# A change to a kernel

A Trainium2 kernel in raw Bass. Each change is traced through the code before it is run; then its result is given, and at the end why.

## The inputs

From the reference program:

~~~python
D_MODEL = 1024
BATCH = 1
SEQ = 1024
DEPTH = 1
DEC_BATCH = 1
DEC_SEQ = 256
PAST_LEN = 128
ATTN_WIDTH = D_MODEL // 2
RWKV_WIDTH = D_MODEL - ATTN_WIDTH
ATTN_HEADS = 4
ATTN_QK_DIM = ATTN_WIDTH // (2 * ATTN_HEADS)
ATTN_V_DIM = 2 * ATTN_QK_DIM
RWKV_HEAD = 64
RWKV_HEADS = RWKV_WIDTH // RWKV_HEAD
DECAY_LORA = 32
AAA_LORA = 32
GATE_LORA = 96
ATTN_COLS = 3 * ATTN_WIDTH
RWKV_COLS = 3 * RWKV_WIDTH + 2 * DECAY_LORA + 2 * AAA_LORA + GATE_LORA
IN_COLS = ATTN_COLS + RWKV_COLS
RWKV_SPLITS = tuple(int(s) for s in np.cumsum([RWKV_WIDTH] * 3 + [DECAY_LORA] * 2 + [AAA_LORA] * 2 + [GATE_LORA])[:-1])
N_EXPERTS = 16
EXPERT_FF = 2 * D_MODEL
CAPACITY_FACTOR = 2
Q_BLOCK = 128
NORM_EPS = 1e-6
GN_EPS = 64e-5
kernel_name = 'hybrid_diffattn_rwkv7_ec_encoder'
_drawn_inputs = setup_inputs
def setup_inputs(seed: int = 0) -> dict:
    key = jax.random.key(seed)
    ks = jax.random.split(key, 32)
    nrm = lambda i, shape, s: jax.random.normal(ks[i], shape, jnp.float32) * s
    L = DEPTH
    return {
        'x_prompt': nrm(0, (BATCH, SEQ, D_MODEL), 1.0),
        'x_sample': nrm(1, (DEC_BATCH, DEC_SEQ, D_MODEL), 1.0),
        'norm1_g': 1.0 + nrm(2, (L, D_MODEL), 0.02),
        'w_in': nrm(3, (L, D_MODEL, IN_COLS), D_MODEL ** -0.5),
        'lambda_qk': nrm(4, (L, 4, ATTN_QK_DIM), 0.1),
        'subln_g': 1.0 + nrm(5, (L, ATTN_V_DIM), 0.02),
        'shift_mu': jax.random.uniform(ks[6], (L, 2, RWKV_COLS), jnp.float32, 0.0, 0.5),
        'w0': jax.random.uniform(ks[7], (L, 2, RWKV_WIDTH), jnp.float32, -6.0, -0.5),
        'w2': nrm(8, (L, 2, DECAY_LORA, RWKV_WIDTH), 0.1 * DECAY_LORA ** -0.5),
        'a0': nrm(9, (L, 2, RWKV_WIDTH), 0.1),
        'a2': nrm(10, (L, 2, AAA_LORA, RWKV_WIDTH), 0.1 * AAA_LORA ** -0.5),
        'g2': nrm(11, (L, GATE_LORA, RWKV_WIDTH), GATE_LORA ** -0.5),
        'k_k': 0.85 + nrm(12, (L, RWKV_WIDTH), 0.02),
        'k_a': 1.0 + nrm(13, (L, RWKV_WIDTH), 0.02),
        'r_k': nrm(14, (L, RWKV_HEADS, RWKV_HEAD), 0.1),
        'lnx_w': 1.0 + nrm(15, (L, RWKV_WIDTH), 0.02),
        'lnx_b': nrm(16, (L, RWKV_WIDTH), 0.02),
        'w_out': nrm(17, (L, D_MODEL, D_MODEL), D_MODEL ** -0.5),
        'norm2_g': 1.0 + nrm(18, (L, D_MODEL), 0.02),
        'w_router': nrm(19, (L, D_MODEL, N_EXPERTS), D_MODEL ** -0.5),
        'w_gate': nrm(20, (L, N_EXPERTS, D_MODEL, EXPERT_FF), D_MODEL ** -0.5),
        'w_up': nrm(21, (L, N_EXPERTS, D_MODEL, EXPERT_FF), D_MODEL ** -0.5),
        'w_down': nrm(22, (L, N_EXPERTS, EXPERT_FF, D_MODEL), EXPERT_FF ** -0.5),
        'final_g': 1.0 + nrm(23, (D_MODEL,), 0.02),
    }
def setup_inputs(seed=0):
    import zlib
    import numpy as np
    out = dict(_drawn_inputs(seed))
    spreads = {}
    factors = {'lambda_qk': 5.417,
     'subln_g': 3.793,
     'w2': 8.0,
     'a0': 3.12,
     'a2': 3.612,
     'k_k': 5.205,
     'k_a': 4.886,
     'lnx_w': 4.621,
     'lnx_b': 7.245,
     'norm2_g': 4.31,
     'final_g': 2.903}
    for name, (base, spread) in spreads.items():
        noise = np.random.default_rng([zlib.crc32(name.encode()), seed]).standard_normal(out[name].shape)
        drawn = base * np.exp(spread * noise) if base else spread * noise
        out[name] = __import__('jax').numpy.asarray(drawn.astype(out[name].dtype))
    for name, factor in factors.items():
        out[name] = (out[name] * factor).astype(out[name].dtype)
    return out
~~~

## The kernel

This version passes the check below. Parts that the changes do not touch are left out, as marked.

~~~python
import math
from contextlib import ExitStack
import concourse.bass as bass
from concourse import mybir
import numpy as np
P = 128
D = 1024
KD = D // P
T0, T1 = 1024, 256
NT = T0 + T1
NTT = NT // P
HEADS_A = 4
AW = 512
RW = 512
RT = RW // P
# ... lines 16 to 18 left out
ZT = 3 * RT + 2
C = 64
NE = 16
# ... lines 22 to 28 left out
CHUNKS = ((0, 512), (512, 512), (1024, 256))
F_R, F_K, F_V, F_KK, F_SIG, F_IC, F_BONUS, F_GATE = 0, 4, 8, 12, 16, 24, 32, 36
N_FEAT = 40
P_MU = 0
P_W0 = P_MU + 2 * ZT
P_A0 = P_W0 + 2 * RT
P_KK = P_A0 + 2 * RT
P_KA = P_KK + RT
P_RK = P_KA + RT
P_LW = P_RK + RT
P_LB = P_LW + RT
N_PAR = P_LB + RT
BIAS_W = T0 + T0 - P
def build(nc, tokens, gains, sub_g, w_in, lam_qk, par, w2, a2, g2, w_out, w_router,
# ... lines 43 to 49 left out
    feat = nc.dram_tensor("feat", (N_FEAT, P, NT), F32).ap()
    resid = nc.dram_tensor("resid", (NT, D), F32).ap()
    h2 = nc.dram_tensor("h2", (NT, D), F32).ap()
    with ExitStack() as ctx:
        def sb(name, shape, dt=F32):
            return ctx.enter_context(nc.sbuf_tensor(name, shape, dt))
        ident = sb("ident", [P, P])
        onesbd = sb("onesbd", [P, P])
# ... lines 58 to 60 left out
        pars = sb("pars", [P, N_PAR])
        muc = sb("muc", [P, ZT])
        cst = sb("cst", [P, 4])
# ... lines 64 to 69 left out
        def at(off, *dims):
            n = int(np.prod(dims))
            v = arena[:, off:off + n]
            if len(dims) == 1:
                return v
            if len(dims) == 2:
                return v.rearrange("p (a b) -> p a b", b=dims[1])
            if len(dims) == 3:
                return v.rearrange("p (a b c) -> p a b c", b=dims[1], c=dims[2])
            return v.rearrange("p (a b c d) -> p a b c d", b=dims[1], c=dims[2], d=dims[3])
        F16 = mybir.dt.float16
        W_SCALE = 256.0
        Q_SCALE = 0.125
        PRODUCTS = ((0, 0), (0, 1), (1, 0))
        A_, B_, C_, D_ = 0, 10240, 20480, 25600
        E_ = D_ + ZT * NT
        hT2 = at(A_, KD * NT).bitcast(F16).rearrange("p (w k n) -> p w k n", w=2, k=KD)
        qk = at(B_, KD, NT)
        vt = at(C_, NTT, AW)
        zt = at(D_, ZT, NT)
        wraw = [at(B_ + (KD - 2 + b) * NT, KD * P) for b in range(2)]
# ... lines 91 to 97 stand in the diff
        g1 = at(D_ + 5 * D, D)
        wv = at(D_ + 8 * D, KD * AW)
        wv2 = at(D_ + 8 * D + KD * AW, KD * AW).bitcast(F16).rearrange("p (w m) -> p w m", w=2)
        assert D_ + 8 * D + 2 * KD * AW <= E_
        ps = ctx.enter_context(nc.psum_tensor("ps", [P, 8 * 512], F32))
        carry = sb("carry", [P, 4])
        def bank(b, n=512):
            return ps[:, b * 512:b * 512 + n]
        sems = {}
        def sem(name):
            sems[name] = ctx.enter_context(nc.semaphore(name))
            return sems[name]
        consts_in = sem("consts_in")
        tables_in = sem("tables_in")
        eps_ready = sem("eps_ready")
        x_in = [sem(f"x_in{b}") for b in range(2)]
# ... lines 114 to 130 left out
        with nc.Block() as block:
            @block.sync
            def _(sp):
                sp.dma_start(ident[:, :], c_mask[:, 0:P]).then_inc(consts_in, 16)
                sp.dma_start(g1, gains[0:1, :].partition_broadcast(P)).then_inc(consts_in, 16)
                for b in range(2):
                    sp.dma_start(xt[:, b], tokens[b * P:(b + 1) * P, :]).then_inc(x_in[b], 16)
                sp.dma_start(pars[:, :], par).then_inc(consts_in, 16)
                sp.dma_start(wv.rearrange("p (k n) -> p k n", n=AW), w_in[:, 2 * AW:3 * AW].rearrange("(k p) n -> p k n", p=P)).then_inc(wv_in, 16)
                with sp.Fori(1, NTT // 2) as j:
                    for b in range(2):
                        sp.wait_ge(x_free[b], j)
                        sp.dma_start(xt[:, b], tokens[ds((2 * j + b) * P, P), :]).then_inc(x_in[b], 16)
# ... lines 144 to 146 left out
                sp.dma_start(onesbd[:, :], c_mask[:, P:2 * P]).then_inc(tables_in, 16)
                sp.dma_start(subg[:, :], sub_g.partition_broadcast(P)).then_inc(tables_in, 16)
                sp.dma_start(causal[:, :, :].rearrange("p a b -> p (a b)"),
                             c_mask[:, 2 * P:2 * P + 4 * C]).then_inc(tables_in, 16)
                sp.dma_start(lvl[:, :, :, :].rearrange("p a b c -> p (a b c)"),
                             c_mask[:, 2 * P + 4 * C:2 * P + (4 + 2 * len(LEVELS)) * C]).then_inc(tables_in, 16)
                sp.dma_start(lamr[:, 0:256], lam_qk.partition_broadcast(P)).then_inc(tables_in, 16)
# ... lines 154 to 174 left out
            def _(act):
                act.wait_ge(eps_ready, 1)
                def pair(j):
                    for b in range(2):
# ... lines 179 to 181 left out
                        act.activation(small[:, 2 + b:3 + b], small[:, b:b + 1], ACT.Sqrt,
                                       bias=cst[:, 0:1], scale=1.0 / D).then_inc(rms_ready, 1)
# ... lines 184 to 195 left out
                def weights_hi(n, b):
                    act.wait_ge(w_in_in[b], 16 * n + 16)
                    act.activation(wb2[:, b, 0], wraw[b], ACT.Copy, scale=W_SCALE).then_inc(w_in_hi, 1)
# ... lines 199 to 216 left out
                def keep_qk(j, b, more):
# ... lines 218 to 220 left out
                    act.activation(qk[:, 2 * j + b, :], ps[:, b * 2048:b * 2048 + NT], ACT.Copy,
                                   scale=(Q_SCALE if 2 * j + b < HEADS_A else 1.0) / W_SCALE).then_inc(proj_out, 1)
# ... lines 223 to 226 left out
            def _(v):
# ... lines 228 to 253 left out
                def weights_lo(j, b):
                    v.wait_ge(w_in_hi, 2 * j + b + 2)
                    v.scalar_tensor_tensor(wb2[:, b, 1], wraw[b], W_SCALE, wb2[:, b, 0],
                                           ALU.mult, ALU.subtract).then_inc(w_in_split, 1)
# ... lines 258 to 270 left out
                with v.Fori(0, ZT // 2) as j:
                    for b in range(2):
# ... lines 273 to 278 left out
                        for step in range(3):
                            for o, c, n in ((1, 0, T0), (T0 + 2, T0, T1)):
                                dst = zt[:, ds(2 * j + b, 1), c:c + n].rearrange("p a b -> p (a b)")
                                if step == 0:
                                    v.tensor_scalar(dst, zpad[:, b, o:o + n], small[:, 8:9], None, ALU.mult)
                                else:
                                    src = zpad[:, b, o - 1:o - 1 + n] if step == 1 else zpad[:, b, o + 1:o + 1 + n]
# ... lines 286 to 294 left out
            def _(pe):
# ... lines 296 to 325 left out
                def project(b):
                    for o, c in CHUNKS:
                        for k in range(KD):
                            for n, (w, x) in enumerate(PRODUCTS):
# ... lines 330 to 334 left out
                    pe.wait_ge(w_in_split, b + 2)
                    project(b)
                with pe.Fori(1, ZT // 2 + 4) as j:
                    for b in range(2):
# ... lines 339 to 446 stand in the diff
                                    lamr[:, 128 * n + 64:128 * n + 128], ALU.mult)
# ... lines 448 to 485 stand in the diff
                v.tensor_scalar(cst[:, 2:3], small[:, 20:21], -LAMBDA_INIT, None, ALU.add)
        bias = [at(E_ + 2 * KD * P, BIAS_W)] + [at(A_ + 4096 + h * BIAS_W, BIAS_W) for h in range(HEADS_A - 1)]
        assert 4096 + (HEADS_A - 1) * BIAS_W <= B_ - A_
        bias_in = sem("bias_in")
        more_bias_in = sem("more_bias_in")
        sc = at(D_ + 2 * NT, 2, 2, T0)
        pd = at(D_ + 2 * NT + 4 * T0, 2, T0)
        pdT = at(D_ + 2 * NT + 6 * T0, 2, KD, P)
        oraw = at(D_ + 2 * NT + 8 * T0, HEADS_A, NTT, P)
        ojunk = at(A_ + 2048, P)
        ostat = at(A_ + 2048 + P, 3, HEADS_A * NTT)
        NR = 5
# ... lines 498 to 512 left out
        with nc.Block() as block:
# ... lines 514 to 568 left out
            def _(act):
                def probs(u):
                    n = units[u][2]
                    for m in range(2):
                        act.wait_ge(scores_read, 2 * u + m + 1)
                        act.activation(sc[:, u % 2, m, 0:n], sc[:, u % 2, m, 0:n], ACT.Exp,
                                       bias=srow[:, u % NR, m:m + 1],
# ... lines 576 to 598 left out
                act.activation(ostat[:, 1], ostat[:, 0], ACT.Sqrt, bias=cst[:, 0:1],
                               scale=1.0 / P).then_inc(act_small, 1)
# ... lines 601 to 649 left out
        yacc = at(B_ + RT * NT, RT, NT)
# ... lines 651 to 738 left out
        with nc.Block() as block:
# ... lines 740 to 900 left out
            def _(v):
                def items(x):
# ... lines 903 to 942 left out
                def step(g):
# ... lines 944 to 968 left out
                    for c in range(2):
# ... lines 970 to 975 left out
                        for d in range(2):
# ... lines 977 to 980 left out
                            first = tokens_of(g, d) + place(d, c) * C
# ... lines 982 to 1004 left out
                    v.drain().then_inc(state_ready[d], 1)
                    blocks(0, d)
                v.wait_ge(zeroed, 1)
                for g in range(NG):
# ... lines 1009 to 1016 stand in the diff
        o8 = D_ + (KD + 2) * D
        x6 = at(o8, 2, D)
        ot2 = at(o8 + 2 * D, 2 * KD * P).bitcast(F16).rearrange("p (b x k n) -> p b x k n", b=2, x=2, k=KD)
        h6 = at(o8 + 4 * D, 2, D)
        hT6 = at(o8 + 6 * D, 2, KD, P)
        o9 = o8 + 8 * D
        wr = at(o9, KD, NE)
        g2n = at(o9 + KD * NE, D)
        junk6 = at(o9 + KD * NE + D, D)
        logit = at(o9 + KD * NE + 2 * D, NTT, NE)
# ... lines 1027 to 1116 stand in the diff
        ring = [at(A_ + n * WCH, WCH) for n in range(RING)]
        ot_ready = sem("ot_ready")
        out_psum = sem("out_psum")
        x2_ready = sem("x2_ready")
# ... lines 1121 to 1140 left out
        with nc.Block() as block:
            @block.sync
            def _(sp):
# ... lines 1144 to 1151 left out
                with sp.Fori(0, NTT // 2 - 1) as j:
                    for b in range(2):
                        store(j, b)
                        sp.wait_ge(x2_stored[b], 16 * j + 16)
                        sp.dma_start(x6[:, b], tokens[ds((2 * j + b + 2) * P, P), :]).then_inc(x6_in[b], 16)
# ... lines 1157 to 1162 left out
            def _(pool):
                with pool.Fori(0, NTT // 2) as j:
                    for b in range(2):
                        pool.wait_ge(out_psum, 2 * j + b + 1)
                        src = qk[:, :, ds((2 * j + b) * P, P)]
                        pool.tensor_copy(ot2[:, b, 0], src)
                        pool.drain()
                        pool.tensor_tensor(ot2[:, b, 1], src, ot2[:, b, 0], ALU.subtract).then_inc(ot_ready, 1)
# ... lines 1171 to 1177 stand in the diff
                            ins = pe.matmul(bank(2 * b + half), ot2[:, b, x, k],
                                            wo2[:, k, w, half * 512:(half + 1) * 512],
                                            start=(k == 0 and n == 0), stop=(k == KD - 1 and n == 2))
                    return ins
                def turn(t, b):
                    pe.wait_ge(h6_ready, t + 1)
                    for k in range(KD):
                        o = (4 + k // 4) * 512 + (k % 4) * P
                        ins = pe.transpose(ps[:, o:o + P], h6[:, b, k * P:(k + 1) * P], ident[:, :])
# ... lines 1187 to 1209 left out
                for t in range(NTT):
                    if t >= 2:
                        pe.wait_ge(affT_read, t - 1)
                    pe.transpose(ps[0:NE, (t % 2) * 512:(t % 2) * 512 + P], logit[:, t], ident[:, :]).then_inc(affT_psum, 1)
            @block.scalar
            def _(act):
                act.drain().then_inc(logit_read, 1)
                def root(t, b):
                    act.wait_ge(x2_ready, t + 1)
                    act.activation(junk6, x6[:, b], ACT.Square, accum_out=small[:, b:b + 1])
                    act.drain()
                    act.activation(small[:, 2 + b:3 + b], small[:, b:b + 1], ACT.Sqrt,
                                   bias=cst[:, 0:1], scale=1.0 / D).then_inc(rms6_ready, 1)
                def keep(t, b):
# ... lines 1224 to 1227 left out
                    act.copy(logit[:, ds(t, 1)].rearrange("p a b -> p (a b)"),
                             bank(6, NE)).then_inc(logit_read, 1)
                root(0, 0)
                with act.Fori(0, NTT // 2 - 1) as j:
                    for b in range(2):
                        keep(j * 2 + b, b)
                        root(j * 2 + (b + 1), 1 - b)
                keep(NTT - 2, 0)
                root(NTT - 1, 1)
# ... lines 1237 to 1240 left out
                for t in range(NTT):
                    act.wait_ge(affT_psum, t + 1)
                    act.copy(aff[:, t * P:(t + 1) * P],
                             ps[0:NE, (t % 2) * 512:(t % 2) * 512 + P]).then_inc(affT_read, 1)
            @block.vector
# ... lines 1246 to 1252 stand in the diff
                        v.wait_ge(x6_in[b], 16 * j + 16)
                        v.scalar_tensor_tensor(x6[:, b], ps[:, b * 1024:(b + 1) * 1024], 1.0 / W_SCALE,
                                               x6[:, b], ALU.mult, ALU.add).then_inc(x2_ready, 1)
                        v.wait_ge(rms6_ready, 2 * j + b + 1)
                        v.reciprocal(small[:, 4 + b:5 + b], small[:, 2 + b:3 + b])
                        v.drain()
                        v.wait_ge(h6_stored[b], 16 * j + 16)
                        v.scalar_tensor_tensor(h6[:, b], x6[:, b], small[:, 4 + b:5 + b], g2n,
                                               ALU.mult, ALU.mult).then_inc(h6_ready, 1)
# ... lines 1262 to 1292 left out
        NFT = FF // P
# ... lines 1294 to 1323 left out
        with nc.Block() as block:
# ... lines 1325 to 1367 left out
            def _(pe):
# ... lines 1369 to 1399 left out
                def down(e):
                    pe.wait_ge(y_gated, e + 1)
                    for c in range(8):
# ... lines 1403 to 1413 left out
                        for f in range(2):
                            n = 2 * c + f
                            for i, (pw, px) in enumerate(PASSES):
                                first, last = n == 0 and i == 0, n == NFT - 1 and i == 2
# ... lines 1418 to 1479 left out
            def _(v):
                def lo(k, e, pieces):
                    for q in pieces:
                        v.wait_ge(w_hi, NP * NK * e + (NP * k + q + 1))
                        v.scalar_tensor_tensor(split[k % SPLIT][:, WCH + q * PW:WCH + (q + 1) * PW],
                                               ring[k % RING][:, q * PW:(q + 1) * PW], W_SCALE,
                                               split[k % SPLIT][:, q * PW:(q + 1) * PW],
                                               ALU.mult, ALU.subtract).then_inc(w_split, 1)
# ... lines 1488 to 1500 left out
                def expert(e, last):
# ... lines 1502 to 1505 left out
                    for n in range(NFT):
# ... lines 1507 to 1514 left out
                        v.tensor_tensor(hid2[:, 1, n], h32[:, n % 2], hid2[:, 0, n], ALU.subtract).then_inc(hid_ready, 1)
# ... lines 1516 to 1557 left out
                    lo(k, 0, range(NP))
                with again(v, 0, NE - 1) as e:
                    expert(e, False)
                expert(NE - 1, True)
# ... lines 1562 to 1568 stand in the diff
        with nc.Block() as block:
            @block.sync
# ... lines 1571 to 1579 stand in the diff
                sp.wait_ge(out_stored, 16 * NTT)
# ... lines 1581 to 1594 stand in the diff
                    v.drain()
                    v.scalar_tensor_tensor(xf[:, t], xf[:, t], small[:, 32 + t:33 + t], gf,
                                           ALU.mult, ALU.mult).then_inc(yf_ready, 1)
def masks():
# ... lines 1599 to 1603 left out
        before = row < col if d == 0 else row > col
        cols += [before, before | (row == col)]
    for d in range(2):
        for m in LEVELS:
            same = row // (2 * m) == col // (2 * m)
            first, second = (row, col) if d == 0 else (col, row)
# ... lines 1610 to 1645 left out
~~~

## The check

Each version is built for the chip and then run in the instruction-level simulator with its race detector on. The run must end, and the outputs must be finite and agree with the reference within bounds. A version can fail by a data race, a semaphore race, a deadlock, NaN or inf, wrong values, a read of memory that it has not written, or a refusal by the build. The simulator fills memory that was never written with NaN and refuses most reads of bytes that still belong to an earlier tile.

## Change 1, to the kernel above

~~~diff
--- before.py
+++ after.py
@@ -91,7 +91,7 @@
         wraw3 = [w.rearrange("p (k n) -> p k n", n=P) for w in wraw]
         wb2 = at(E_, 2 * KD * P).bitcast(F16).rearrange("p (b w m) -> p b w m", b=2, w=2)
         zpad = at(E_ + 2 * KD * P, 2, NT + 3)
-        loraw = at(E_, 4 * RW)
+        loraw = at(E_, RW)
         xt = at(D_, 2, D)
         hb = at(D_ + 2 * D, 2, D)
         junk = at(D_ + 4 * D, D)
@@ -339,108 +339,176 @@
                         pe.wait_ge(w_in_split, 2 * j + b + 2)
                         pe.wait_ge(proj_out, 2 * j + b - 1)
                         project(b)
-        sq = at(A_, 2, NT)
-        oba = at(A_ + 2 * NT, 2, NT)
+        sqk = at(A_, 2, NT)
+        rk = at(A_ + 2 * NT, 2, NT)
         obv = at(A_ + 4 * NT, 2, NT)
-        tmp = at(A_ + 6 * NT, 2, NT)
+        oba = [at(E_ + 2 * KD * P, 4, 512), at(A_ + 6 * NT, 4, 512)]
+        krs = at(A_ + 6 * NT + 4 * 512, RT, NTT, 2)
+        assert 6 * NT + 4 * 512 + RT * NTT * 2 <= B_ - A_
         lora_in = sem("lora_in")
-        loraw_zero = sem("loraw_zero")
         tanh_done = sem("tanh_done")
-        sq_ready = sem("sq_ready")
-        pre_psum = sem("pre_psum")
-        root_ready = sem("root_ready")
-        pset_read = sem("pset_read")
-        oba_full = sem("oba_full")
-        obv_full = sem("obv_full")
+        squared = sem("squared")
+        var_psum = sem("var_psum")
+        std_ready = sem("std_ready")
+        rstd_ready = sem("rstd_ready")
+        rk_ready = sem("rk_ready")
+        lora_psum = sem("lora_psum")
+        lora_read = sem("lora_read")
+        chunk_psum = sem("chunk_psum")
+        chunk_read = sem("chunk_read")
         oba_stored = [sem(f"oba_stored{b}") for b in range(2)]
         obv_stored = [sem(f"obv_stored{b}") for b in range(2)]
         act_small = sem("act_small")
         lam_dot = sem("lam_dot")
-        items = []
-        for f in range(RT):
-            items.append(("kk", f, 0, F_KK + f))
-            for d in range(2):
-                items.append(("sig", f, d, F_SIG + RT * d + f))
-                items.append(("ic", f, d, F_IC + RT * d + f))
-                if d == 0:
-                    items.append(("bonus", f, 0, F_BONUS + f))
-            items.append(("gate", f, 0, F_GATE + f))
-        sums = [n for n in range(len(items)) if items[n][0] in ("kk", "bonus")]
-        acts = [n for n in range(len(items)) if n not in sums]
-        n_sums = [sum(1 for x in items[:n] if x[0] in ("kk", "bonus")) for n in range(len(items) + 1)]
         Z_LORA, Z_GATE = 3 * RT, 3 * RT + 1
+        JOBS = (("gate", 0), ("gate", 1), ("kk", 0), ("bonus", 0), ("kk", 1), ("bonus", 1),
+                ("kk", 2), ("bonus", 2), ("gate", 2), ("kk", 3), ("bonus", 3), ("gate", 3))
+        F_OF = {"kk": F_KK, "bonus": F_BONUS, "gate": F_GATE}
+        LGROUP = [(f, o, c) for f in range(RT) for o, c in CHUNKS]
+        JB = 4
         with nc.Block() as block:
             @block.sync
             def _(sp):
-                sp.wait_ge(loraw_zero, 1)
                 for n, w in enumerate((w2[0], w2[1], a2[0], a2[1])):
-                    sp.dma_start(loraw[32 * n:32 * n + 32, RW * n:RW * (n + 1)], w).then_inc(lora_in, 16)
+                    sp.dma_start(loraw[32 * n:32 * n + 32, :], w).then_inc(lora_in, 16)
                 sp.dma_start(g2s[:, :], g2).then_inc(lora_in, 16)
-                for a, n in enumerate(acts):
-                    sp.wait_ge(oba_full, a + 1)
-                    sp.dma_start(feat[items[n][3]], oba[:, a % 2]).then_inc(oba_stored[a % 2], 16)
+                for g, (f, o, c) in enumerate(LGROUP):
+                    sp.wait_ge(lora_read, 4 * g + 4)
+                    sp.dma_start(feat[F_SIG + f:F_SIG + f + 3 * RT + 1:RT, :, o:o + c].rearrange("t p n -> p t n"),
+                                 oba[g % 2][:, :, 0:c]).then_inc(oba_stored[g % 2], 16)
                 for b in range(2):
-                    sp.wait_ge(oba_stored[b], 16 * len(acts[b::2]))
+                    sp.wait_ge(oba_stored[b], 16 * (len(LGROUP) // 2))
             @block.gpsimd
             def _(pool):
-                for s, n in enumerate(sums):
-                    pool.wait_ge(obv_full, s + 1)
-                    pool.dma_start(feat[items[n][3]], obv[:, s % 2]).then_inc(obv_stored[s % 2], 16)
+                for q, (what, f) in enumerate(JOBS):
+                    pool.wait_ge(chunk_read, 3 * q + 3)
+                    pool.dma_start(feat[F_OF[what] + f], obv[:, q % 2]).then_inc(obv_stored[q % 2], 16)
                 for b in range(2):
-                    pool.wait_ge(obv_stored[b], 16 * len(sums[b::2]))
+                    pool.wait_ge(obv_stored[b], 16 * (len(JOBS) // 2))
                 pool.wait_ge(z_stored, 16)
             @block.tensor
             def _(pe):
+                head_col = onesbd[:, :].rearrange("p (a b) -> p a b", b=C)[:, :, 0]
                 pe.wait_ge(tables_in, 5 * 16)
-                for n, (what, f, d, _) in enumerate(items):
-                    if what in ("kk", "bonus"):
-                        pe.wait_ge(sq_ready, n_sums[n + 1])
-                    if n >= 2:
-                        pe.wait_ge(pset_read, n - 1)
-                    if n == acts[0]:
+                def lora(g):
+                    f, o, c = LGROUP[g]
+                    if g == 0:
                         pe.wait_ge(tanh_done, 1)
                         pe.wait_ge(lora_in, 5 * 16)
-                    for o, c in CHUNKS:
-                        dst = ps[:, (n % 2) * 2048 + o:(n % 2) * 2048 + o + c]
-                        if what in ("kk", "bonus"):
-                            ins = pe.matmul(dst, onesbd[:, :], sq[:, n_sums[n] % 2, o:o + c], start=True, stop=True)
-                        elif what == "gate":
+                    for n in range(4):
+                        if g:
+                            pe.wait_ge(lora_read, 4 * g + n - 3)
+                        pe.matmul(bank(n, c), loraw[32 * n:32 * n + 32, f * P:(f + 1) * P],
+                                  zt[32 * n:32 * n + 32, Z_LORA, o:o + c], start=True, stop=True
+                                  ).then_inc(lora_psum, 1)
+                def head_sums(f):
+                    pe.wait_ge(squared, f + 1)
+                    for t in range(NTT):
+                        o = 7 * 512 + 2 * (NTT * f + t)
+                        ins = pe.matmul(ps[:, o:o + 2], sqk[:, f % 2, t * P:(t + 1) * P], head_col,
+                                        start=True, stop=True)
+                    ins.then_inc(var_psum, 1)
+                def job(q):
+                    what, f = JOBS[q]
+                    if what == "kk":
+                        pe.wait_ge(rstd_ready, f + 1)
+                    elif what == "bonus":
+                        pe.wait_ge(rk_ready, f + 1)
+                    for n, (o, c) in enumerate(CHUNKS):
+                        if q:
+                            pe.wait_ge(chunk_read, 3 * q + n - 2)
+                        dst = ps[:, JB * 512 + o:JB * 512 + o + c]
+                        if what == "gate":
                             ins = pe.matmul(dst, g2s[:, f * P:(f + 1) * P], zt[0:GATE, Z_GATE, o:o + c],
                                             start=True, stop=True)
+                        elif what == "bonus":
+                            ins = pe.matmul(dst, onesbd[:, :], rk[:, f % 2, o:o + c], start=True, stop=True)
                         else:
-                            w = (d if what == "sig" else 2 + d) * RW + f * P
-                            ins = pe.matmul(dst, loraw[:, w:w + P], zt[:, Z_LORA, o:o + c], start=True, stop=True)
-                    ins.then_inc(pre_psum, 1)
+                            for t in range(o // P, (o + c) // P):
+                                for h in range(2):
+                                    x = JB * 512 + t * P
+                                    ins = pe.matmul(ps[C * h:C * h + C, x:x + P],
+                                                    krs[:, f, t, h:h + 1].broadcast_to([P, C]),
+                                                    ident[:, :], start=True, stop=True)
+                        ins.then_inc(chunk_psum, 1)
+                lora(0)
+                head_sums(0)
+                lora(1)
+                head_sums(1)
+                lora(2)
+                job(0)
+                lora(3)
+                head_sums(2)
+                lora(4)
+                job(1)
+                head_sums(3)
+                lora(5)
+                lora(6)
+                for q in range(2, len(JOBS)):
+                    job(q)
+                    if q + 5 < len(LGROUP):
+                        lora(q + 5)
             @block.scalar
             def _(act):
                 act.activation(zt[0:64, Z_LORA, :], zt[0:64, Z_LORA, :], ACT.Tanh)
                 act.activation(zt[0:GATE, Z_GATE, :], zt[0:GATE, Z_GATE, :], ACT.Sigmoid).then_inc(tanh_done, 1)
+                def sigmoids(g):
+                    f, o, c = LGROUP[g]
+                    if g >= 2:
+                        act.wait_ge(oba_stored[g % 2], 16 * (g // 2))
+                    for n, first in enumerate((P_W0, P_W0 + RT, P_A0, P_A0 + RT)):
+                        act.wait_ge(lora_psum, 4 * g + n + 1)
+                        act.activation(oba[g % 2][:, n, 0:c], bank(n, c), ACT.Sigmoid,
+                                       bias=pars[:, first + f:first + f + 1]).then_inc(lora_read, 1)
+                for g in range(5):
+                    sigmoids(g)
+                for f in range(RT):
+                    act.wait_ge(var_psum, f + 1)
+                    act.activation(krs[:, f].rearrange("p a b -> p (a b)"),
+                                   ps[:, 7 * 512 + 2 * NTT * f:7 * 512 + 2 * NTT * (f + 1)],
+                                   ACT.Sqrt).then_inc(std_ready, 1)
+                for g in range(5, len(LGROUP)):
+                    sigmoids(g)
                 act.wait_ge(lam_dot, 1)
                 act.activation(small[:, 18:20], small[:, 16:18], ACT.Exp).then_inc(act_small, 1)
-                for n, (what, f, d, _) in enumerate(items):
-                    src = ps[:, (n % 2) * 2048:(n % 2) * 2048 + NT]
-                    act.wait_ge(pre_psum, n + 1)
-                    if what in ("kk", "bonus"):
-                        i = n_sums[n]
-                        if i >= 2:
-                            act.wait_ge(obv_full, i - 1)
-                        act.activation(tmp[:, i % 2], src, ACT.Sqrt if what == "kk" else ACT.Copy)
-                        act.drain().then_inc(root_ready, 1)
-                    else:
-                        a = n - n_sums[n]
-                        if a >= 2:
-                            act.wait_ge(oba_stored[a % 2], 16 * (a // 2))
-                        if what == "gate":
-                            act.copy(oba[:, a % 2], src)
-                        else:
-                            first = P_W0 if what == "sig" else P_A0
-                            act.activation(oba[:, a % 2], src, ACT.Sigmoid,
-                                           bias=pars[:, first + RT * d + f:first + RT * d + f + 1])
-                        act.drain().then_inc(oba_full, 1)
-                    act.drain().then_inc(pset_read, 1)
             @block.vector
             def _(v):
-                v.memset(loraw, 0.0).then_inc(loraw_zero, 1)
+                def square(f):
+                    dst = sqk[:, f % 2]
+                    if f >= 2:
+                        v.wait_ge(var_psum, f - 1)
+                    v.tensor_scalar(dst, zt[:, RT + f], pars[:, P_KK + f:P_KK + f + 1], None, ALU.mult)
+                    v.drain()
+                    v.tensor_tensor(dst, dst, dst, ALU.mult).then_inc(squared, 1)
+                def weighted(f):
+                    if f >= 2:
+                        v.wait_ge(chunk_psum, 3 * JOBS.index(("bonus", f - 2)) + 3)
+                    v.scalar_tensor_tensor(rk[:, f % 2], zt[:, f], pars[:, P_RK + f:P_RK + f + 1], zt[:, RT + f],
+                                           ALU.mult, ALU.mult).then_inc(rk_ready, 1)
+                def invert(f):
+                    x = krs[:, f].rearrange("p a b -> p (a b)")
+                    v.wait_ge(std_ready, f + 1)
+                    v.tensor_scalar(x, x, 1e-12, None, ALU.max)
+                    v.drain()
+                    v.reciprocal(x, x).then_inc(rstd_ready, 1)
+                def job(q):
+                    what, f = JOBS[q]
+                    if q >= 2:
+                        v.wait_ge(obv_stored[q % 2], 16 * (q // 2))
+                    for n, (o, c) in enumerate(CHUNKS):
+                        v.wait_ge(chunk_psum, 3 * q + n + 1)
+                        dst, src = obv[:, q % 2, o:o + c], ps[:, JB * 512 + o:JB * 512 + o + c]
+                        if what == "gate":
+                            ins = v.tensor_copy(dst, src)
+                        elif what == "bonus":
+                            ins = v.tensor_tensor(dst, src, zt[:, 2 * RT + f, o:o + c], ALU.mult)
+                        else:
+                            ins = v.scalar_tensor_tensor(dst, zt[:, RT + f, o:o + c], pars[:, P_KK + f:P_KK + f + 1],
+                                                         src, ALU.mult, ALU.mult)
+                        ins.then_inc(chunk_read, 1)
+                square(0)
+                square(1)
+                weighted(0)
                 v.wait_ge(tables_in, 5 * 16)
                 for n in range(2):
                     v.tensor_tensor(lamr[:, 256 + 64 * n:320 + 64 * n], lamr[:, 128 * n:128 * n + 64],
@@ -448,38 +516,18 @@
                 v.drain()
                 v.tensor_reduce(small[:, 16:18], lamr[:, 256:384].rearrange("p (a b) -> p a b", b=64),
                                 AX, ALU.add).then_inc(lam_dot, 1)
-                def operand(n):
-                    what, f, _, _ = items[n]
-                    if n_sums[n] >= 2:
-                        last = [m for m in range(n) if items[m][0] in ("kk", "bonus")][-2]
-                        v.wait_ge(pre_psum, last + 1)
-                    dst = sq[:, n_sums[n] % 2]
-                    if what == "kk":
-                        v.tensor_scalar(dst, zt[:, RT + f], pars[:, P_KK + f:P_KK + f + 1], None, ALU.mult)
-                        v.drain()
-                        v.tensor_tensor(dst, dst, dst, ALU.mult).then_inc(sq_ready, 1)
-                    else:
-                        v.scalar_tensor_tensor(dst, zt[:, f], pars[:, P_RK + f:P_RK + f + 1], zt[:, RT + f],
-                                               ALU.mult, ALU.mult).then_inc(sq_ready, 1)
-                operand(sums[0])
-                for s, n in enumerate(sums):
-                    if s + 1 < len(sums):
-                        operand(sums[s + 1])
-                    what, f, _, _ = items[n]
-                    v.wait_ge(root_ready, s + 1)
-                    if what == "kk":
-                        v.tensor_scalar(tmp[:, s % 2], tmp[:, s % 2], 1e-12, None, ALU.max)
-                        v.drain()
-                        v.reciprocal(tmp[:, s % 2], tmp[:, s % 2])
-                        v.drain()
-                    if s >= 2:
-                        v.wait_ge(obv_stored[s % 2], 16 * (s // 2))
-                    if what == "kk":
-                        v.scalar_tensor_tensor(obv[:, s % 2], zt[:, RT + f], pars[:, P_KK + f:P_KK + f + 1],
-                                               tmp[:, s % 2], ALU.mult, ALU.mult)
-                    else:
-                        v.tensor_tensor(obv[:, s % 2], tmp[:, s % 2], zt[:, 2 * RT + f], ALU.mult)
-                    v.drain().then_inc(obv_full, 1)
+                square(2)
+                square(3)
+                job(0)
+                weighted(1)
+                job(1)
+                for f in range(RT):
+                    invert(f)
+                for q in range(2, len(JOBS)):
+                    job(q)
+                    what, f = JOBS[q]
+                    if what == "bonus" and f + 2 < RT:
+                        weighted(f + 2)
                 v.wait_ge(act_small, 1)
                 v.tensor_tensor(small[:, 20:21], small[:, 19:20], small[:, 18:19], ALU.subtract)
                 v.drain()
@@ -1009,8 +1057,8 @@
                     step(g)
         bonus = at(A_, RT, NT)
         gate = at(R2, RT, NT)
-        cen = at(A_ + RT * NT, 2, NT)
-        csq = at(A_ + (RT + 2) * NT, 2, NT)
+        csq = at(A_ + RT * NT, 2, NT)
+        rstd = at(A_ + (RT + 2) * NT, 2, NTT, 2)
         wo_raw = at(D_ + 2 * D, KD, D)
         assert KD == 2 * RT
         wo2 = at(D_, KD * D).bitcast(F16).rearrange("p (k w n) -> p k w n", k=KD, w=2)
@@ -1027,90 +1075,130 @@
         lstat = at(o9 + KD * NE + 2 * D + NTT * NE, 2, NTT)
         aff = at(o9 + KD * NE + 2 * D + NTT * NE + 2 * NTT, NT)[0:NE]
         assert o9 + KD * NE + 2 * D + NTT * NE + 2 * NTT + NT <= E_ + 2 * KD * P + 2 * (NT + 3)
-        inv_s = at(o9 + KD * NE + D, 2, NT)
-        assert o9 + KD * NE + D + 2 * NT <= E_ + 2 * KD * P + 2 * (NT + 3)
         post_in = sem("post_in")
-        wo_in = sem("wo_in")
+        wo_in = [sem(f"wo_in{b}") for b in range(2)]
         wo_hi = sem("wo_hi")
         wo_lo = sem("wo_lo")
         x6_in = [sem(f"x6_in{b}") for b in range(2)]
         normed_ready = sem("normed_ready")
         sum_psum = sem("sum_psum")
         centred = sem("centred")
-        var_psum = sem("var_psum")
-        std_ready = sem("std_ready")
-        post_done = sem("post_done")
+        rstd_psum = sem("rstd_psum")
         with nc.Block() as block:
             @block.sync
             def _(sp):
                 sp.dma_start(bonus, feat[F_BONUS:F_BONUS + RT].rearrange("t p n -> p t n")).then_inc(post_in, 16)
                 sp.dma_start(gate, feat[F_GATE:F_GATE + RT].rearrange("t p n -> p t n")).then_inc(post_in, 16)
-                sp.dma_start(wo_raw, w_out.rearrange("(k p) n -> p k n", p=P)).then_inc(wo_in, 16)
-                sp.dma_start(wr, w_router.rearrange("(k p) n -> p k n", p=P)).then_inc(wo_in, 16)
-                sp.dma_start(g2n, gains[1:2, :].partition_broadcast(P)).then_inc(wo_in, 16)
+                for b in range(2):
+                    sp.dma_start(wo_raw[:, RT * b:RT * b + RT], w_out[RT * b * P:(RT * b + RT) * P]
+                                 .rearrange("(k p) n -> p k n", p=P)).then_inc(wo_in[b], 16)
                 for b in range(2):
                     sp.dma_start(x6[:, b], tokens[b * P:(b + 1) * P, :]).then_inc(x6_in[b], 16)
+                sp.dma_start(g2n, gains[1:2, :].partition_broadcast(P)).then_inc(tables_in, 16)
+                sp.dma_start(wr, w_router.rearrange("(k p) n -> p k n", p=P)).then_inc(tables_in, 16)
             @block.gpsimd
             def _(pool):
                 pool.wait_ge(post_in, 32)
-                for f in range(RT):
-                    for k in (2 * f, 2 * f + 1):
-                        pool.wait_ge(wo_hi, k + 1)
-                        pool.tensor_tensor(wo2[:, k, 1], wo_raw[:, k], wo2[:, k, 0], ALU.subtract).then_inc(wo_lo, 1)
+                for f in range(RT - 1):
                     pool.wait_ge(normed_ready, f + 1)
-                    pool.tensor_tensor(yacc[:, f], cen[:, f % 2], gate[:, f], ALU.mult).then_inc(post_done, 1)
+                    pool.tensor_tensor(yacc[:, f], yacc[:, f], gate[:, f], ALU.mult)
             @block.tensor
             def _(pe):
-                def head_sum(b, src):
-                    for o, c in CHUNKS:
-                        ins = pe.matmul(ps[:, b * 2048 + o:b * 2048 + o + c], onesbd[:, :], src[:, o:o + c],
-                                        start=True, stop=True)
-                    return ins
-                for f in range(RT):
+                head_col = onesbd[:, :].rearrange("p (a b) -> p a b", b=C)[:, :, 0]
+                def head_sum(f):
                     if f:
                         pe.wait_ge(centred, f)
-                    head_sum(0, yacc[:, f]).then_inc(sum_psum, 1)
-                    pe.wait_ge(std_ready, 2 * f + 1)
-                    head_sum(1, csq[:, f % 2]).then_inc(var_psum, 1)
+                    for o, c in CHUNKS:
+                        ins = pe.matmul(ps[:, o:o + c], onesbd[:, :], yacc[:, f, o:o + c], start=True, stop=True)
+                    ins.then_inc(sum_psum, 1)
+                def token_var(f):
+                    pe.wait_ge(squared, RT + f + 1)
+                    for t in range(NTT):
+                        o = (3 + 4 * (f % 2)) * 512 + 2 * t
+                        ins = pe.matmul(ps[:, o:o + 2], csq[:, f % 2, t * P:(t + 1) * P], head_col,
+                                        start=True, stop=True)
+                    ins.then_inc(var_psum, 1)
+                def spread(f):
+                    pe.wait_ge(rstd_ready, RT + f + 1)
+                    if f:
+                        pe.wait_ge(normed_ready, f)
+                    for t in range(NTT):
+                        for h in range(2):
+                            ins = pe.matmul(ps[C * h:C * h + C, 2048 + t * P:2048 + (t + 1) * P],
+                                            rstd[:, f % 2, t, h:h + 1].broadcast_to([P, C]),
+                                            ident[:, :], start=True, stop=True)
+                    ins.then_inc(rstd_psum, 1)
+                head_sum(0)
+                head_sum(1)
+                token_var(0)
+                for f in range(RT):
+                    if f + 2 < RT:
+                        head_sum(f + 2)
+                    spread(f)
+                    if f + 1 < RT:
+                        token_var(f + 1)
             @block.scalar
             def _(act):
-                for f in range(RT):
+                def square(f):
                     act.wait_ge(centred, f + 1)
-                    act.activation(csq[:, f % 2], cen[:, f % 2], ACT.Square).then_inc(std_ready, 1)
-                    act.wait_ge(var_psum, f + 1)
+                    act.activation(csq[:, f % 2], yacc[:, f], ACT.Square).then_inc(squared, 1)
+                def root(f):
+                    act.wait_ge(var_psum, RT + f + 1)
                     if f >= 2:
-                        act.wait_ge(normed_ready, f - 1)
-                    act.activation(inv_s[:, f % 2], ps[:, 2048:2048 + NT], ACT.Sqrt, bias=cst[:, 1:2],
-                                   scale=1.0 / 64).then_inc(std_ready, 1)
-                    if f == 0:
-                        act.wait_ge(wo_in, 48)
-                    for k in (2 * f, 2 * f + 1):
-                        act.activation(wo_raw[:, k], wo_raw[:, k], ACT.Copy, scale=W_SCALE)
-                        act.drain()
+                        act.wait_ge(rstd_psum, f - 1)
+                    act.activation(rstd[:, f % 2].rearrange("p a b -> p (a b)"),
+                                   bank(3 + 4 * (f % 2), 2 * NTT), ACT.Sqrt, bias=cst[:, 1:2],
+                                   scale=1.0 / C).then_inc(std_ready, 1)
+                def weights_hi(b):
+                    act.wait_ge(wo_in[b], 16)
+                    for k in range(RT * b, RT * b + RT):
                         if k >= 2:
                             act.wait_ge(wo_lo, k - 1)
-                        act.copy(wo2[:, k, 0], wo_raw[:, k]).then_inc(wo_hi, 1)
+                        act.activation(wo2[:, k, 0], wo_raw[:, k], ACT.Copy, scale=W_SCALE).then_inc(wo_hi, 1)
+                square(0)
+                for f in range(RT):
+                    if f + 1 < RT:
+                        square(f + 1)
+                    root(f)
+                    if f >= 2:
+                        weights_hi(f - 2)
             @block.vector
             def _(v):
                 def centre(f):
                     v.wait_ge(sum_psum, f + 1)
+                    v.scalar_tensor_tensor(yacc[:, f], ps[:, 0:NT], -1.0 / C, yacc[:, f],
+                                           ALU.mult, ALU.add).then_inc(centred, 1)
+                def invert(f):
+                    v.wait_ge(std_ready, RT + f + 1)
+                    x = rstd[:, f % 2].rearrange("p a b -> p (a b)")
+                    v.reciprocal(x, x).then_inc(rstd_ready, 1)
+                def normed(f):
+                    y = yacc[:, f]
+                    v.wait_ge(rstd_psum, f + 1)
+                    v.scalar_tensor_tensor(y, y, pars[:, P_LW + f:P_LW + f + 1], ps[:, 2048:2048 + NT],
+                                           ALU.mult, ALU.mult)
+                    v.drain()
+                    if f == 0:
+                        v.wait_ge(post_in, 32)
+                    v.scalar_tensor_tensor(y, y, pars[:, P_LB + f:P_LB + f + 1], bonus[:, f],
+                                           ALU.add, ALU.add).then_inc(normed_ready, 1)
+                def weights_lo(b):
+                    for k in range(RT * b, RT * b + RT):
+                        v.wait_ge(wo_hi, k + 1)
+                        v.scalar_tensor_tensor(wo2[:, k, 1], wo_raw[:, k], W_SCALE, wo2[:, k, 0],
+                                               ALU.mult, ALU.subtract).then_inc(wo_lo, 1)
+                centre(0)
+                centre(1)
+                for f in range(RT):
+                    invert(f)
+                    if f + 2 < RT:
+                        centre(f + 2)
+                    normed(f)
+                    if f == RT - 1:
+                        v.drain()
+                        v.tensor_tensor(yacc[:, f], yacc[:, f], gate[:, f], ALU.mult)
                     if f >= 2:
-                        v.wait_ge(post_done, f - 1)
-                    v.scalar_tensor_tensor(cen[:, f % 2], ps[:, 0:NT], -1.0 / 64, yacc[:, f],
-                                           ALU.mult, ALU.add).then_inc(centred, 1)
-                centre(0)
-                v.wait_ge(post_in, 32)
-                for f in range(RT):
-                    if f + 1 < RT:
-                        centre(f + 1)
-                    v.wait_ge(std_ready, 2 * f + 2)
-                    v.reciprocal(inv_s[:, f % 2], inv_s[:, f % 2])
-                    v.drain()
-                    v.scalar_tensor_tensor(cen[:, f % 2], cen[:, f % 2], pars[:, P_LW + f:P_LW + f + 1],
-                                           inv_s[:, f % 2], ALU.mult, ALU.mult)
-                    v.drain()
-                    v.scalar_tensor_tensor(cen[:, f % 2], cen[:, f % 2], pars[:, P_LB + f:P_LB + f + 1],
-                                           bonus[:, f], ALU.add, ALU.add).then_inc(normed_ready, 1)
+                        weights_lo(f - 2)
         RING = 6
         AHEAD = 5
         WCH = 2048
@@ -1171,7 +1259,7 @@
             @block.tensor
             def _(pe):
                 pe.drain().then_inc(out_psum, 2)
-                pe.wait_ge(wo_in, 48)
+                pe.wait_ge(tables_in, 7 * 16)
                 def project(t, b, half):
                     for k in range(KD):
                         for n, (x, w) in enumerate(PRODUCTS):
@@ -1246,7 +1334,7 @@
             def _(v):
                 for b in range(2):
                     v.drain().then_inc(h6_stored[b], 16)
-                v.wait_ge(wo_in, 48)
+                v.wait_ge(tables_in, 7 * 16)
                 with v.Fori(0, NTT // 2) as j:
                     for b in range(2):
                         v.wait_ge(out_psum, 2 * j + b + 3)
@@ -1562,7 +1650,9 @@
         xf = at(A_, NTT, D)
         gf = at(D_ + 4 * D, D)
         jf = at(D_ + 5 * D, D)
-        xf_in = [sem(f"xf_in{b}") for b in range(NTT // 2)]
+        xf_in = sem("xf_in")
+        XF = [(x_in[0], 16 * (NTT // 2)), (x_in[1], 16 * (NTT // 2)), (x6_in[0], 16 * (NTT // 2)),
+              (x6_in[1], 16 * (NTT // 2)), (xf_in, 0)]
         rmsf = sem("rmsf")
         yf_ready = sem("yf_ready")
         out_stored = sem("out_stored")
@@ -1571,9 +1661,9 @@
             def _(sp):
                 for b in range(NTT // 2):
                     sp.dma_start(xf[:, 2 * b:2 * b + 2], resid[2 * b * P:(2 * b + 2) * P, :]
-                                 .rearrange("(t p) n -> p t n", p=P)).then_inc(xf_in[b], 16)
+                                 .rearrange("(t p) n -> p t n", p=P)).then_inc(XF[b][0], 16)
                     if b == 0:
-                        sp.dma_start(gf, gains[2:3, :].partition_broadcast(P)).then_inc(xf_in[0], 16)
+                        sp.dma_start(gf, gains[2:3, :].partition_broadcast(P)).then_inc(tables_in, 16)
                 for t in range(NTT):
                     sp.wait_ge(yf_ready, t + 1)
                     sp.dma_start(out[t * P:(t + 1) * P, :], xf[:, t]).then_inc(out_stored, 16)
@@ -1581,14 +1671,14 @@
             @block.scalar
             def _(act):
                 for t in range(NTT):
-                    act.wait_ge(xf_in[t // 2], 32 if t < 2 else 16)
+                    act.wait_ge(XF[t // 2][0], XF[t // 2][1] + 16)
                     act.activation(jf, xf[:, t], ACT.Square, accum_out=small[:, t:t + 1])
                     act.drain()
                     act.activation(small[:, 16 + t:17 + t], small[:, t:t + 1], ACT.Sqrt,
                                    bias=cst[:, 0:1], scale=1.0 / D).then_inc(rmsf, 1)
             @block.vector
             def _(v):
-                v.wait_ge(xf_in[0], 32)
+                v.wait_ge(tables_in, 8 * 16)
                 for t in range(NTT):
                     v.wait_ge(rmsf, t + 1)
                     v.reciprocal(small[:, 32 + t:33 + t], small[:, 16 + t:17 + t])
~~~

### Trace

1. Hunks in order.
- `loraw` shrinks to 512 columns at `E_`.
- Feature block rewritten: `sqk`, `rk`, `obv`, `oba[0..1]`, `krs`; LoRA matmuls with K=32 into banks 0-3; jobs in banks 4-6; head sums in bank 7; new semaphores.
- The vector tail of that block becomes a fixed order of `square`, `weighted`, `invert`, `job`.
- Post block: `csq`, `rstd`; `yacc` normed in place; `squared`, `var_psum`, `std_ready`, `rstd_ready` reused with offset RT; banks 0-2, 3/7, 4-6; `wo_in[b]`; `g2n`, `wr` on `tables_in`.
- Later waits become `tables_in >= 7*16`.
- Final block: `XF` reuses `x_in`, `x6_in`; `gf` on `tables_in`.

2. Space. A_ region: 6·1280 + 2048 + 80 = 9808 ≤ 10240. `oba[0]` takes 2048 columns at `E_+2048`, inside `zpad` (2566). `loraw` is 512 columns, all 128 partitions written by four DMAs of 32 rows, so the removed memset and `loraw_zero` wait are not needed.

3. LoRA matmuls. Both operands start at partition 32n, for n = 0..3, which the Trainium skill, "TensorE: Matmul & The Clock Gate", lists as legal row positions (0/32/64/96). Each row tile writes its own bank n, so different row tiles do not share a bank. `lora(g)` n waits `lora_read >= 4g+n-3`, the read of bank n in group g-1 (count 4(g-1)+n+1). The store slice `F_SIG+f : +13 : 4` gives 16+f, 20+f, 24+f, 28+f: sig d0, sig d1, ic d0, ic d1, matching bias order. PE issues groups 0-6, then q+5 = 7..11: all twelve.

4. Bank 7 in the feature block. `head_sums(f)` writes columns 20f..20f+19 of bank 7, all 128 partitions. ACT reads bank 7 in `Sqrt` f after `var_psum >= f+1` only. Can `head_sums(3)` write bank 7 while ACT reads it for f=0? ACT reaches `Sqrt` 0 after `sigmoids(4)`, which needs `lora_psum` = 20, i.e. `lora(4)`. PE order: `head_sums(2)`, `lora(4)`, `job(1)`, `head_sums(3)`. Matmuls finish in order, so `head_sums(0..2)` precede `Sqrt` 0. `head_sums(3)` does not: it waits `squared >= 4` only, and `job(1)` before it waits `chunk_read` 1..3, a vector count with no link to ACT's `Sqrt`. ACT's `Sqrt` 0, 1, 2 wait `var_psum` 1, 2, 3, already met. So the PE write to columns 60-79 and ACT reads of columns 0-59 in bank 7 are unordered. The Trainium skill, "PSUM — Partial Sum Buffer", states that two engines on one bank and quadrant collide even at disjoint columns. This is a PSUM bank conflict.

5. Indirect order for step 4? `job(1)` PE needs vector `job(0)`, which needs PE `job(0)`, which precedes `lora(3)`. ACT's contribution to PE before `head_sums(3)`: `lora(4)` waited `lora_read` ≤ 16, sigmoids of group 3. Nothing from after `sigmoids(4)`. The other direction would need `var_psum >= 4` before `Sqrt` 0; the wait is `f + 1`. No chain exists.

6. Deadlock in this block? Vector: `square(2)` waits `var_psum >= 1`, `square(3)` `>= 2`; both head sums precede PE `job(0)`. PE `job(2)` (kk 0) waits `rstd_ready >= 1`; vector `invert(0..3)` needs `std_ready` to 4, which needs `head_sums(3)`, issued earlier. `lora(5)` needs `lora_read` 17..20 (before Sqrt); `lora(6)` needs `sigmoids(5)`, after the Sqrts, available. `weighted(2)` follows vector `job(3)`, waits `chunk_psum >= 12`, met; its consumer is q=7. `weighted(3)` after q=5, consumer q=10. `lam_dot` is raised early. The run can progress.

7. Job banks. Chunk n of job q uses bank 4+n and waits `chunk_read >= 3q+n-2`, the vector read of chunk n of job q-1. For kk, tiles t = 0-3, 4-7, 8-9 land in banks 4, 5, 6, halves at partitions 0 and 64. out[m, n] = Σ_k krs[k]·ident[k, n] = krs[n], the token's head value. `obv` slot reuse waits `obv_stored >= 16*(q//2)`, one DMA in flight per semaphore. On the step-0 stationary operand `broadcast_to([P, C])` the Trainium skill does not say. `head_col` picks columns 0 and 64 of `onesbd`; its content is built in left-out lines.

8. Post block counts. `squared`, `var_psum`, `std_ready`, `rstd_ready` each end the feature block at 4, so offsets `RT+f+1` fit. PE order: hs0, hs1, tv0, hs2, spread0, tv1, hs3, spread1, tv2, spread2, tv3, spread3. `token_var(2)` rewrites bank 3: it follows `spread(1)`, which waited `rstd_ready >= 6`, after `root(0)` and `root(1)`. Ordered. `csq` slot 0: ACT `square(2)` follows `root(0)`, which waited for tv0. `rstd` slot reuse waits `rstd_psum >= f-1`. `spread(f)` waits `normed_ready >= f` before banks 4-6. `head_sum(f)` waits `centred >= f`. `normed(f)` writes `yacc[:, f]` after `rstd_psum`, which descends from `square(f)` and, through `invert`, from `centre(f)`.

9. Weight split. `wo2[k]` fills columns kD of `D_`, `wo_raw[k]` sits at (k+2)D; writing `wo2[k,0]` overwrites `wo_raw[k-2]`, guarded by `wo_lo >= k-1`. ACT `weights_hi(0)` runs at f=2 after `root(2)`; k=2 waits `wo_lo >= 1` from vector `weights_lo(0)`, after `normed(2)`, which needs `invert(2)` and `spread(2)`: available. `root(3)` comes after `weights_hi(0)`, `invert(3)` after `weights_lo(0)`: `wo_hi` to 4 arrives first. No cycle.

10. `tables_in`: five loads give 80, `g2n` and `wr` give 112, waited in full; `gf` gives 128. `x_in[b]`: 1 + 4 loads = 80; `x6_in[b]`: 1 + 4 = 80; `XF` waits 96. These match `16*(NTT//2)+16`.

11. Weighing. Counts, values and progress hold. The one fault found is step 4: TensorE's `head_sums(3)` write into bank 7 is unordered against ScalarE's `Sqrt` reads of the same bank for f = 0..2, missing on every schedule because no wait chain exists. A possible build refusal of the step-0 stationary operand would come earlier but rests on no stated rule. The forecast is a PSUM bank conflict reported as a data race.

Verdict before the run: it fails with a data race (chance of passing: 22 in 100).

### Result

The version failed with a data race.

~~~text
PsumBankConflict: PSUM bank conflict (core 0): Activation READ(ps) and the earlier PE WRITE(ps) both use PSUM bank 7, partitions 0-31, and nothing orders them: the earlier instruction is PE instruction #1966 and engine Activation is only synchronized with PE instructions through #1957.
Prior Instruction I-1408 :  PE Matmult out=[dt.float32@ps_set+3654:[[4096, 128], [1, 2]]] in=[dt.float32@onesbd_set:[[128, 128], [64, 2]], dt.float32@arena_set+1920:[[48140, 128], [1, 128]]] start_tensor_calc=True stop_tensor_calc=True tile_size=(128, 128) tile_position=(0, 0) 
Current Instruction I-1653 : ACT Activation wait:S[var_psum]>=1 out=[dt.float32@arena_set+9728:[[48140, 128], [1, 20]]] in=[dt.float32@ps_set+3584:[[4096, 128], [1, 20]], 0, 1, 0] func=ActivationFunctionType.Sqrt  update:S[std_ready]++1
~~~

## Trying a fix

Step 4 found this fault. The prior PE write at `ps_set+3654` is bank 7, column 70, tile 5 of `head_sums(3)`; the current ACT read of 20 columns from 3584 is `Sqrt` 0, released by `S[var_psum]>=1`. Every root must wait for all `RT` head sums.

~~~diff
--- before.py
+++ after.py
@@ -464,5 +464,5 @@
                     sigmoids(g)
                 for f in range(RT):
-                    act.wait_ge(var_psum, f + 1)
+                    act.wait_ge(var_psum, RT)
                     act.activation(krs[:, f].rearrange("p a b -> p (a b)"),
                                    ps[:, 7 * 512 + 2 * NTT * f:7 * 512 + 2 * NTT * (f + 1)],
~~~

With `var_psum` at 4, every feature-block matmul into bank 7 is finished before ScalarE reads it. The new risk is a cycle: `head_sums(3)` needs `lora(4)`, which needs `lora_read` up to 16, and `job(1)`, which needs vector `job(0)`. ACT has already run `sigmoids(4)`, and vector `invert` comes later, so none arises. Later counts stay unchanged. A second fault hidden in the post block or in left-out lines remains possible but looks unlikely. Chance of passing: 86 in 100.

The patched version passed the check.

The pass confirms that waiting for `RT` orders ScalarE's bank 7 reads after all four `head_sums` and brings no deadlock; the patched version was not run on a chip. It cures the fault. It gives up any overlap of `Sqrt` 0 to 2 with `job(1)` and `head_sums(3)`. Another place to mend is TensorE's order: `head_sums(3)` issued before `lora(4)` would be covered by `lora_psum` 20; that order was not run.

## Why change 1 failed

The deciding rule: two engines that access one bank and quadrant at the same time collide even at disjoint columns. The Trainium skill, "PSUM — Partial Sum Buffer", states it. Before the change, item n used banks 0-2 or 4-6 by `n % 2`, and TensorE waited `pset_read` before it wrote a set of banks again; no bank was shared between results still to be read and results still to be written.

On a chip, whenever the two overlap in time, that page says the run ends with a collision error and the reader mostly gets wrong data; the overlap on hardware is not run.

The trace in hindsight. Step 4 decided it, and the run reported the pair it named. Step 5 named the missing `var_psum >= 4`, which is what the patch supplies. The doubt in steps 7 and 11 about the `broadcast_to([P, C])` stationary operand is settled for the build and the simulator: the patched version has that operand and passed. Step 7 left the content of `head_col` to left-out lines; the pass bears out its use, since the outputs agreed within bounds. The progress argued in step 6 also holds with the stronger wait. The trace named no second fault, and the patched version showed none.

To carry over. When several small matmul results are packed into disjoint columns of one PSUM bank and quadrant, check that each ScalarE or VectorE read of that bank is ordered, before or after, against every TensorE write to it, including writes to other columns, and not only against the write it consumes. The same holds for any two accesses by different engines to one bank and quadrant, two reads included.
